# A change to a kernel

A Trainium2 kernel in Tile. Each change is traced through the code before it is run; then its result is given, and at the end why.

## The inputs

From the reference program:

~~~python
D_MODEL = 1024
BATCH = 1
SEQ = 256
DEPTH = 2
N_A = (DEPTH + 1) // 2
N_B = DEPTH // 2
HEAD_DIM = 64
A_GROUPS = 3
A_HEADS_PER_GROUP = 5
A_HEADS = A_GROUPS * A_HEADS_PER_GROUP
A_WIDTH = A_HEADS * HEAD_DIM
DILATED_PATTERNS = ((128, 1), (512, 4), (2048, 16))
QUERY_BLOCK = 128
ROT_DIM = HEAD_DIM // 4
ROPE_THETA = 500000.0
NEG_INF = -1e30
CHUNK = 128
GMLP_HALF = 2 * D_MODEL
GMLP_GROUPS = 8
N_EXPERT_GROUPS = 4
EXPERTS_PER_GROUP = 4
N_EXPERTS = N_EXPERT_GROUPS * EXPERTS_PER_GROUP
TOP_K_INNER = 2
D_EXPERT = 256
EPS = 1e-6
kernel_name = "hybrid_dilated_attn_gmlp_hmoe_encoder"
_drawn_inputs = setup_inputs
def setup_inputs(seed: int = 0) -> dict:
    key = jax.random.key(seed)
    ks = jax.random.split(key, 24)
    f32 = jnp.float32
    def nrm(k, shape, fan_in, s=1.0):
        return jax.random.normal(k, shape, f32) * (s * fan_in ** -0.5)
    def gain(k, shape):
        return 1.0 + 0.02 * jax.random.normal(k, shape, f32)
    D = D_MODEL
    return {
        "x": jax.random.normal(ks[0], (BATCH, SEQ, D), f32),
        "c": jax.random.normal(ks[1], (BATCH, D), f32),
        "norm_mix": gain(ks[2], (DEPTH, D)),
        "norm_ffn": gain(ks[3], (DEPTH, D)),
        "w_ada": nrm(ks[4], (DEPTH, D, 6 * D), D, 0.5),
        "b_ada": 0.01 * jax.random.normal(ks[5], (DEPTH, 6 * D), f32),
        "a_w_qkv": nrm(ks[6], (N_A, D, 3 * A_WIDTH), D),
        "a_w_o": nrm(ks[7], (N_A, A_WIDTH, D), A_WIDTH),
        "b_w_in": nrm(ks[8], (N_B, D, 2 * GMLP_HALF), D),
        "b_v_gain": gain(ks[9], (N_B, GMLP_HALF)),
        "b_w_s": nrm(ks[10], (N_B, GMLP_GROUPS, CHUNK, CHUNK), CHUNK),
        "b_b_s": 1.0 + 0.01 * jax.random.normal(ks[11], (N_B, GMLP_GROUPS, CHUNK), f32),
        "b_w_o": nrm(ks[12], (N_B, GMLP_HALF, D), GMLP_HALF),
        "r_w_group": nrm(ks[13], (DEPTH, D, N_EXPERT_GROUPS), D),
        "r_b_group": 0.01 * jax.random.normal(ks[14], (DEPTH, N_EXPERT_GROUPS), f32),
        "r_w_expert": nrm(ks[15], (DEPTH, N_EXPERT_GROUPS, D, EXPERTS_PER_GROUP), D),
        "r_b_expert": 0.01 * jax.random.normal(ks[16], (DEPTH, N_EXPERT_GROUPS, EXPERTS_PER_GROUP), f32),
        "e_w_gate": nrm(ks[17], (DEPTH, N_EXPERTS, D, D_EXPERT), D),
        "e_w_up": nrm(ks[18], (DEPTH, N_EXPERTS, D, D_EXPERT), D),
        "e_w_down": nrm(ks[19], (DEPTH, N_EXPERTS, D_EXPERT, D), D_EXPERT),
        "final_norm": gain(ks[20], (D,)),
    }
def setup_inputs(seed=0):
    import zlib
    import numpy as np
    out = dict(_drawn_inputs(seed))
    spreads = {}
    factors = {'norm_mix': 4.728,
     'norm_ffn': 3.771,
     'b_ada': 2.864,
     'b_v_gain': 8.0,
     'b_b_s': 8.0,
     'r_b_group': 5.013,
     'r_b_expert': 8.0,
     'final_norm': 2.951}
    for name, (base, spread) in spreads.items():
        noise = np.random.default_rng([zlib.crc32(name.encode()), seed]).standard_normal(out[name].shape)
        drawn = base * np.exp(spread * noise) if base else spread * noise
        out[name] = __import__('jax').numpy.asarray(drawn.astype(out[name].dtype))
    for name, factor in factors.items():
        out[name] = (out[name] * factor).astype(out[name].dtype)
    return out
~~~

## The kernel

This version passes the check below. Parts that the changes do not touch are left out, as marked.

~~~python
from contextlib import ExitStack
import concourse.bass as bass
import concourse.tile as tile
from concourse import mybir
from concourse._compat import with_exitstack
F32 = mybir.dt.float32
F32R = mybir.dt.float32r
BF16 = mybir.dt.bfloat16
I32 = mybir.dt.int32
U32 = mybir.dt.uint32
AF = mybir.ActivationFunctionType
OP = mybir.AluOpType
AX = mybir.AxisListType
PSUM = bass.MemoryType.PSUM
P = 128
D = 1024
T = 256
DC = D // P
NB = T // P
NH = 15
HD = 64
NE = 16
CAP = 64
NEG = -1e30
EPS = 1e-6
POS = (0, 2, 1)
W8, W4, K1 = 16, 8, 10
C_ID, C_TRI, C_IOTA, C_I4, C_COS, C_SIN, C_FOLD, C_N = 0, 128, 256, 320, 324, 340, 356, 388
K_B, K_NORM, K_VG, K_N = 0, 96, 128, 144
@with_exitstack
def encoder(ctx: ExitStack, tc: tile.TileContext, a: dict, out: bass.AP, dbg=None):
    nc = tc.nc
    ctx.enter_context(tc.manual_schedule())
    const = ctx.enter_context(tc.tile_pool(name="const", bufs=1))
    w8 = ctx.enter_context(tc.tile_pool(name="w8", bufs=W8))
    w4 = ctx.enter_context(tc.tile_pool(name="w4", bufs=W4))
    k1 = ctx.enter_context(tc.tile_pool(name="k1", bufs=K1))
    sm = ctx.enter_context(tc.tile_pool(name="sm", bufs=3))
    ps = ctx.enter_context(tc.tile_pool(name="ps", bufs=1, space=PSUM))
    def big(name, shape=(P, 2048), dt=F32):
        return w8.tile(list(shape), dt, name=name, tag="w8")
    def mid(name, shape=(P, D), dt=F32):
        return w4.tile(list(shape), dt, name=name, tag="w4")
    def small(name, shape=(P, T), dt=F32):
        return k1.tile(list(shape), dt, name=name, tag="k1")
    def warm(n):
        p = bank("warm")
        for _ in range(n):
            mm(p, zeros[:, 0:P], zeros, start=True, stop=True)
    def load(name, src, shape=(P, 2048)):
        t = big(name, shape)
        nc.sync.dma_start(t, src)
        return t
    def bank(name, shape=(P, 512)):
        return ps.tile(list(shape), F32, name=name, tag="b", bufs=4)
    def bank2(name, shape=(P, 1024)):
        return ps.tile(list(shape), F32, name=name, tag="s", bufs=2)
    mm = nc.tensor.matmul
    V, S, G = nc.vector, nc.scalar, nc.gpsimd
    def rows(src, n):
        return bass.AP(tensor=src.tensor, offset=src.offset, ap=[[0, P], [1, n]])
    X = [const.tile([P, D], F32, name=f"X{b}") for b in range(NB)]
    cact = const.tile([P, D], F32, name="cact")
    cst = const.tile([P, C_N], F32, name="cst")
# ... lines 65 to 68 left out
    cols = const.tile([P, K_N], F32, name="cols")
    nc.scalar.dma_start(cols, a["cols"])
    bp1 = const.tile([P, 96], F32, name="bp1")
    wr = const.tile([P, 2, DC, 32], F32, name="wr")
    rb = const.tile([P, 40], F32, name="rb")
    ident = cst[:, C_ID:C_ID + P]
    iota = cst[:, C_IOTA:C_IOTA + CAP]
    iota4 = cst[:, C_I4:C_I4 + 4]
    junk = const.tile([P, D], BF16, name="junk")
    nhalf = const.tile([P, 1], F32, name="nhalf")
    G.memset(nhalf, -0.5)
    tri = const.tile([P, P], BF16, name="tri")
    G.tensor_copy(tri, cst[:, C_TRI:C_TRI + P])
    ones = const.tile([P, P], BF16, name="ones")
    G.memset(ones, 1.0)
    zeros = const.tile([P, 512], BF16, name="zeros")
    G.memset(zeros, 0.0)
    LG = const.tile([P, NB, 8], F32, name="LG")
    G.memset(LG, NEG)
    LS = const.tile([P, NB, 8], F32, name="LS")
    G.memset(LS, NEG)
    modc = [const.tile([P, 48], F32, name=f"modc{l}") for l in range(2)]
    GS = {}
    ada_next = [0]
    gt = {}
    def ada_cols(l, i):
        if i < 8:
            return (i, 8 + i)
        if i < 12:
            return (16 + 2 * (i - 8), 17 + 2 * (i - 8))
        if i < 20:
            return (24 + i - 12, 32 + i - 12)
        return (40 + 2 * (i - 20), 41 + 2 * (i - 20))
    def gains(l, f, j0, j1):
        if (l, f) not in GS:
            GS[l, f] = (const.tile([P, DC], F32, name=f"G{l}{f}"), const.tile([P, DC], F32, name=f"B{l}{f}"))
        g, b = GS[l, f]
        sh, sc = (24, 32) if f else (0, 8)
        kb = K_B + 48 * l
        kn = K_NORM + 16 * l + 8 * f
        for j in [slice(j0, j1)]:
            o = lambda base: slice(base + j0, base + j1)
            V.tensor_tensor(g[:, j], modc[l][:, o(sc)], bp1[:, o(48 * l + sc)], op=OP.add)
            V.tensor_tensor(g[:, j], g[:, j], cols[:, o(kn)], op=OP.mult)
            V.tensor_tensor(b[:, j], modc[l][:, o(sh)], cols[:, o(kb + sh)], op=OP.add)
    def row_gate(l, f):
        c0 = 40 if f else 16
        col = sm.tile([P, DC], F32, name="gcol")
        V.tensor_tensor(col, modc[l][:, c0:c0 + 8], cols[:, K_B + 48 * l + c0:K_B + 48 * l + c0 + 8], op=OP.add)
        g = const.tile([P, D], F32, name=f"gt{l}{f}", tag="gt", bufs=2)
        for h in range(2):
            p = bank("pgt", (P, 4, P))
            for j in range(4):
                nc.tensor.transpose(p[:, j, :], col[:, 4 * h + j:4 * h + j + 1].to_broadcast([P, P]), ident)
            S.activation(g[:, h * 512:(h + 1) * 512], p.rearrange("p a b -> p (a b)"), AF.Copy)
        gt[l, f] = g
    def ada(n):
        for _ in range(n):
            if ada_next[0] >= 48:
                return
            l, i = divmod(ada_next[0], 24)
            ada_next[0] += 1
            ada_tile(l, i, load("wada", a["w_ada"][l, i]))
            if i == 7 and l > 0:
                gains(l, 0, 0, 8)
            elif i == 19:
                gains(l, 1, 0, 8)
    def ada_tile(l, i, w):
        for h, c in enumerate(ada_cols(l, i)):
            V.scalar_tensor_tensor(junk, w[:, h * D:(h + 1) * D], 1.0, cact, op0=OP.mult, op1=OP.mult,
                                   accum_out=modc[l][:, c:c + 1])
    def rstd_of(src, b):
        ss = sm.tile([P, 2], F32, name="ss")
        S.activation(junk, src, AF.Square, scale=1.0 / 32.0, accum_out=ss[:, 0:1])
        V.tensor_scalar_add(ss[:, 1:2], ss[:, 0:1], EPS)
        r = sm.tile([P, 1], F32, name="rstd")
        G.tensor_tensor(r, ss[:, 1:2], nhalf, op=OP.pow)
        return r
    def transpose_rows(xn, b, evac):
        for h in range(2):
            p = bank("ptr", (P, 4, P))
            for j in range(4):
                nc.tensor.transpose(p[:, j, :], xn[:, (4 * h + j) * P:(4 * h + j + 1) * P], ident)
            evac(b, h, p)
    def split(w, n, eng, m=P):
        hi, lo = mid("whi", dt=F32R), mid("wlo", dt=F32R)
        S.activation(hi[:m, :n], w, AF.Copy)
        eng.tensor_tensor(lo[:m, :n], w, hi[:m, :n].bitcast(F32), op=OP.subtract)
        return hi, lo
    def residual(y, g, b):
        t = mid("rt")
        for n in range(2):
            sl = slice(n * 512, (n + 1) * 512)
            V.tensor_tensor(t[:, sl], y[:, sl], g[:, sl], op=OP.mult)
            (V if n else G).tensor_tensor(X[b][:, sl], X[b][:, sl], t[:, sl], op=OP.add)
    RT = {}
    def router_prep(l):
        g, bb = GS[l, 1]
        wg = const.tile([P, DC, 32], F32, name="wg", tag="wg", bufs=1)
        V.tensor_tensor(wg, wr[:, l], g[:, :, None].to_broadcast([P, DC, 32]), op=OP.mult)
        p = bank("plb", (P, 20))
        for k in range(DC):
            mm(p, bb[:, k:k + 1].to_broadcast([P, P]), wr[:, l, k, 0:20], start=(k == 0), stop=(k == 7))
        lb = sm.tile([P, 20], F32, name="lb", bufs=1)
        V.tensor_tensor(lb, p, rb[:, 20 * l:20 * l + 20], op=OP.add)
        RT[l] = (wg, lb)
    def three(x, w):
        return ((x[0], w[0]), (x[0], w[1]), (x[1], w[0]))
    def attention():
# ... lines 178 to 183 left out
        def evac(b, h, p):
            o = xnT[:, 4 * h:4 * h + 4, b * P:(b + 1) * P]
            if h:
                V.tensor_copy(o, p)
            else:
                S.activation(o, p, AF.Copy)
# ... lines 190 to 195 left out
        def acc(b, n):
            return pq[b, n][:, :480] if n < 2 else pk[b][:, (n - 2) * 512:(n - 2) * 512 + 480]
        def project(o, j, w):
            for b in range(NB):
                for i, (x_, w_) in enumerate(three(hx, w)):
                    for n in range(2):
                        mm(o(b, n), x_[:, j, b * P:(b + 1) * P], w_[:, n * 480:(n + 1) * 480],
                           start=(j == 0 and i == 0), stop=(j == 7 and i == 2))
# ... lines 204 to 219 left out
        QK = [big("QK", (P, 30, HD)) for b in range(NB)]
# ... lines 221 to 229 left out
        VV = big("VV", (P, NB, 960))
        QT = [big("QT", (P, 8, T)) for _ in range(2)]
        def rope(b):
            r1, r2 = QK[b][:, :, 0:8], QK[b][:, :, 8:16]
            cos = cst[:, None, C_COS + 8 * b:C_COS + 8 * b + 8].to_broadcast([P, 30, 8])
            sin = cst[:, None, C_SIN + 8 * b:C_SIN + 8 * b + 8].to_broadcast([P, 30, 8])
            t = mid("rope", (P, 4, 30, 8))
            V.tensor_tensor(t[:, 0], r1, cos, op=OP.mult)
            V.tensor_tensor(t[:, 1], r2, sin, op=OP.mult)
            V.tensor_tensor(t[:, 2], r2, cos, op=OP.mult)
            V.tensor_tensor(t[:, 3], r1, sin, op=OP.mult)
            V.tensor_tensor(r1, t[:, 0], t[:, 1], op=OP.subtract)
            V.tensor_tensor(r2, t[:, 2], t[:, 3], op=OP.add)
        def turn_qk(b, u):
            p = bank2("pT", (P, 8, P))
            for c in range(8):
                w = P if c < 7 else HD
                src = QK[b].rearrange("p h d -> p (h d)")[:, u * 960 + c * P:u * 960 + c * P + w]
                nc.tensor.transpose(p[:w, c, :], src, ident)
            sl = slice(b * P, (b + 1) * P)
            S.activation(QT[u][:, 0:7, sl], p[:, 0:7, :], AF.Copy)
            V.tensor_copy(QT[u][:HD, 7, sl], p[:HD, 7, :])
# ... lines 252 to 275 left out
        def score(s):
            h, qb = divmod(s, 2)
            p = bank2("pS")
            for g in range(3):
                i = 3 * h + g
                r = slice((i % 2) * HD, (i % 2) * HD + HD)
                mm(p[:, POS[g] * T:(POS[g] + 1) * T], QT[0][r, i // 2, qb * P:(qb + 1) * P], QT[1][r, i // 2, :],
                   start=True, stop=True)
            return p
        def soften(s, p):
            e = mid("prob", (P, 768))
            mn = sm.tile([P, 1], F32, name="mn")
            V.tensor_tensor_reduce(e, p[:, :768], mask[:, s % 2, :], -0.125, -NEG, OP.add, OP.min, mn)
            tot[s] = sm.tile([P, 1], F32, name="tot")
            S.activation(e, e, AF.Exp, bias=mn, scale=-1.0, accum_out=tot[s])
            prob[s] = e
        def normalise(s):
            ri = sm.tile([P, 1], F32, name="ri")
            V.reciprocal(ri, tot.pop(s))
            V.tensor_scalar_mul(prob[s], prob[s], ri)
        def turn(s):
            h, qb = divmod(s, 2)
            if qb == 0:
                PT[h] = big("PT", (P, 6, T))
            e = prob.pop(s)
            for u in range(2):
                p = bank("pP", (P, 3, P))
                for c in range(3):
                    k = (3 * u + c) * P
                    nc.tensor.transpose(p[:, c, :], e[:, k:k + P], ident)
                S.activation(PT[h][:, 3 * u:3 * u + 3, qb * P:(qb + 1) * P], p, AF.Copy)
# ... lines 307 to 321 left out
        def load_wo(i):
            if i < 3:
                wo[i] = load("wo", a["w_o"][2 * i * P:(2 * i + 2) * P, :].rearrange("(k p) d -> p k d", p=P), (P, 2, D))
            else:
                wo[i] = big("wo", (P, 2, D))
                nc.sync.dma_start(wo[i][:, 0, :], a["w_o"][6 * P:7 * P, :])
                nc.sync.dma_start(wo[i][:HD, 1, :], a["w_o"][7 * P:7 * P + HD, :])
        def split_wo(c):
            m = P if c < 7 else HD
            return split(wo[c // 2][:m, c % 2, :], D, G, m)
# ... lines 332 to 362 left out
        for b in range(NB):
            for c in (6, 7):
                proj_out(y, b, ox, ws[c], c, P if c < 7 else HD, False, c == 7)
            residual(y[b], gt[0, 0], b)
    def proj_out(y, b, x, w, c, m, first, last):
        for i, (x_, w_) in enumerate(three(x, w)):
            for n in range(2):
                mm(y[b][:, n * 512:(n + 1) * 512], x_[:m, c, b * P:(b + 1) * P], w_[:m, n * 512:(n + 1) * 512],
                   start=(first and i == 0), stop=(last and i == 2))
    def gating():
        g, bb = GS[1, 0]
        hx = (big("hhi", (P, DC, T), F32R), big("hlo", (P, DC, T), F32R))
        rs = [rstd_of(X[b], b) for b in range(NB)]
        xn = [mid("xn") for b in range(NB)]
        for b in range(NB):
            V.tensor_scalar_mul(xn[b], X[b], rs[b])
        def evac(b, h, p):
            t = mid("hk", (P, 4, P))
            for j in range(4):
                k = 4 * h + j
                if j % 2:
                    S.activation(t[:, j, :], p[:, j, :], AF.Identity, bias=bb[:, k:k + 1], scale=g[:, k:k + 1])
                else:
                    V.tensor_scalar(t[:, j, :], p[:, j, :], g[:, k:k + 1], bb[:, k:k + 1],
                                    op0=OP.mult, op1=OP.add)
            o = hx[0][:, 4 * h:4 * h + 4, b * P:(b + 1) * P]
            S.activation(o, t, AF.Copy)
            V.tensor_tensor(hx[1][:, 4 * h:4 * h + 4, b * P:(b + 1) * P], t, o.bitcast(F32), op=OP.subtract)
        for b in range(NB):
            transpose_rows(xn[b], b, evac)
        win, ws = {}, {}
        def fetch(i):
            if i < 32:
                t = i // 2
                if i % 2 == 0:
                    win[t] = load("win", a["w_in"][t])
                ws[i] = split(win[t][:, (i % 2) * D:(i % 2 + 1) * D], D, G)
                if i % 2:
                    del win[t]
        wo, wos = {}, {}
        def fetch_o(c):
            if c < 16:
                if c % 2 == 0:
                    wo[c // 2] = load("bwo", a["b_wo"][c // 2], (P, 2, D))
                wos[c] = split(wo[c // 2][:, c % 2, :], D, G)
        vv = [big("vv") for b in range(NB)]
        st = [sm.tile([P, 4, 6], F32, name="bst") for b in range(NB)]
        fetch(0)
        fetch(1)
        for n in range(4):
            pv = [bank("pvv") for b in range(NB)]
            for q in range(4):
                i = 4 * n + q
                fetch(i + 2)
                w = ws.pop(i)
                for b in range(NB):
                    for k in range(2):
                        kc = 2 * q + k
                        for u, (x_, w_) in enumerate(three(hx, w)):
                            mm(pv[b], x_[:, kc, b * P:(b + 1) * P], w_[:, k * 512:(k + 1) * 512],
                               start=(kc == 0 and u == 0), stop=(kc == 7 and u == 2))
            for b in range(NB):
                S.activation(vv[b][:, n * 512:(n + 1) * 512], pv[b], AF.Gelu)
                V.bn_stats(st[b][:, n, :], vv[b][:, n * 512:(n + 1) * 512])
            ada(2)
        for b in range(NB):
            mv = sm.tile([P, 2], F32, name="bmv")
            V.bn_aggr(mv, st[b].rearrange("p a b -> p (a b)"))
            r = sm.tile([P, 2], F32, name="lrs")
            V.tensor_scalar_add(r[:, 0:1], mv[:, 1:2], EPS)
            G.tensor_tensor(r[:, 1:2], r[:, 0:1], nhalf, op=OP.pow)
            V.tensor_scalar(vv[b], vv[b], mv[:, 0:1], r[:, 1:2], op0=OP.subtract, op1=OP.mult)
        wb = big("wb", (P, 2, 8, P))
        wsb, bsb = wb[:, 0], wb[:, 1]
        nc.sync.dma_start(wsb, a["w_s"])
        nc.sync.dma_start(bsb, rows(a["b_s"], D))
        gx = ([big("ghi", (P, 8, T), F32R) for _ in range(2)], [big("glo", (P, 8, T), F32R) for _ in range(2)])
        uT = {}
        def gate_chunk(c):
            p = bank("pvs", (P, T))
            for b in range(NB):
                mm(p[:, b * P:(b + 1) * P], vv[b][:, c * P:(c + 1) * P], wsb[:, c // 2, :], start=True, stop=True)
            t = small("gch", (P, NB, P))
            V.scalar_tensor_tensor(t, p.rearrange("p (b q) -> p b q", b=NB), cols[:, K_VG + c:K_VG + c + 1],
                                   bsb[:, c // 2:c // 2 + 1, :].to_broadcast([P, NB, P]), op0=OP.mult, op1=OP.add)
            tf = t.rearrange("p b q -> p (b q)")
            V.tensor_tensor(tf, tf, uT[c // 4][:, c % 4, :], op=OP.mult)
            hi = gx[0][c // 8][:, c % 8, :]
            S.activation(hi, tf, AF.Copy)
            V.tensor_tensor(gx[1][c // 8][:, c % 8, :], tf, hi.bitcast(F32), op=OP.subtract)
        for n in range(4):
            pu = [bank("pu", (P, 2, T)) for _ in range(2)]
            for q in range(4):
                i = 16 + 4 * n + q
# ... lines 457 to 460 left out
                for k in range(2):
                    kc = 2 * q + k
                    for f in range(4):
                        for u, (x_, w_) in enumerate(three(hx, w)):
                            mm(pu[f // 2][:, f % 2, :], w_[:, k * 512 + f * P:k * 512 + (f + 1) * P], x_[:, kc, :],
                               start=(kc == 0 and u == 0 and f % 2 == 0), stop=(kc == 7 and u == 2),
                               skip_group_check=True)
                if n > 0:
                    gate_chunk(4 * (n - 1) + q)
            uT[n] = mid("uT", (P, 4, T))
            for u in range(2):
                S.activation(uT[n][:, 2 * u:2 * u + 2, :], pu[u], AF.Gelu)
            ada(1)
        y = [bank2("y") for b in range(NB)]
        for c in range(16):
# ... lines 476 to 478 left out
            if 2 <= c < 5:
                gate_chunk(11 + c)
            xg = (gx[0][c // 8], gx[1][c // 8])
            for b in range(NB):
                if c < 14:
# ... lines 484 to 494 left out
    def experts(l):
        g, bb = GS[l, 1]
# ... lines 497 to 518 left out
        L = sm.tile([P, NB, 16], F32, name="L", bufs=1)
        for b in range(NB):
            mm(pt[:, b, :], lt[:, b * P:(b + 1) * P], cst[:, C_FOLD:C_FOLD + 32], start=True, stop=True)
        for b in range(NB):
            V.scalar_tensor_tensor(LG[:, b, 0:4], pt[:, b, 0:4], rs[b], lb[:, 0:4], op0=OP.mult, op1=OP.add)
        for b in range(NB):
            V.scalar_tensor_tensor(L[:, b, :], pt[:, b, 4:20], rs[b], lb[:, 4:20], op0=OP.mult, op1=OP.add)
        xnf = big("xnf", (P, NB, D))
        xhi = big("xhi", (P, NB, D), F32R)
        xlo = big("xlo", (P, NB, D), F32R)
        for b in range(NB):
            S.activation(xnf[:, b, :], X[b], AF.Copy, scale=rs[b])
            S.activation(xhi[:, b, :], X[b], AF.Copy, scale=rs[b])
            G.tensor_tensor(xlo[:, b, :], xnf[:, b, :], xhi[:, b, :].bitcast(F32), op=OP.subtract)
        m8 = sm.tile([P, 2, NB, 8], F32, name="m8", bufs=1)
        i8 = sm.tile([P, 2, NB, 8], U32, name="i8", bufs=1)
        for b in range(NB):
            V.max(m8[:, 0, b, :], LG[:, b, :])
        for b in range(NB):
            V.max_index(i8[:, 0, b, :], m8[:, 0, b, :], LG[:, b, :])
        fi = sm.tile([P, 3, NB], F32, name="fi", bufs=1)
        V.tensor_copy(fi[:, 0, :], i8[:, 0, :, 0])
        ohg = sm.tile([P, NB, 4], F32, name="ohg", bufs=1)
        i4 = iota4[:, None, :].to_broadcast([P, NB, 4])
        V.tensor_tensor(ohg, i4, fi[:, 0, :, None].to_broadcast([P, NB, 4]), op=OP.is_equal)
        tmp = sm.tile([P, NB, 4, 4], F32, name="tmp", bufs=1)
        for b in range(NB):
            V.tensor_tensor(tmp[:, b], L[:, b, :].rearrange("p (g e) -> p e g", e=4),
                            ohg[:, b, None, :].to_broadcast([P, 4, 4]), op=OP.mult)
        V.tensor_reduce(LS[:, :, 0:4], tmp, axis=AX.X, op=OP.add)
        for b in range(NB):
            V.max(m8[:, 1, b, :], LS[:, b, :])
        for b in range(NB):
            V.max_index(i8[:, 1, b, :], m8[:, 1, b, :], LS[:, b, :])
        V.tensor_copy(fi[:, 1:3, :], i8[:, 1, :, 0:2].rearrange("p b k -> p k b"))
        oh = sm.tile([P, 2, NB, 4], F32, name="oh", bufs=1)
        for k in range(2):
            V.tensor_tensor(oh[:, k], i4, fi[:, 1 + k, :, None].to_broadcast([P, NB, 4]), op=OP.is_equal)
        ain = sm.tile([P, NB, 4], F32, name="ain", bufs=1)
        V.tensor_tensor(ain, oh[:, 0], oh[:, 1], op=OP.add)
        a16 = sm.tile([P, NB, 4, 4], BF16, name="a16", bufs=1)
        for b in range(NB):
            V.tensor_tensor(a16[:, b], ohg[:, b, :, None].to_broadcast([P, 4, 4]),
                            ain[:, b, None, :].to_broadcast([P, 4, 4]), op=OP.mult)
        af = a16.rearrange("p b g e -> p b (g e)")
        pr = bank("pr", (P, NB, NE))
        mm(pr[:, 0, :], tri, af[:, 0, :], start=True, stop=True)
        mm(pr[:, 1, :], ones, af[:, 0, :], start=True, stop=False)
        mm(pr[:, 1, :], tri, af[:, 1, :], start=False, stop=True)
        rk = sm.tile([P, NB, NE], F32, name="rk", bufs=1)
        V.tensor_tensor(rk, pr, af, op=OP.mult)
        sel = big("sel", (P, NB, NE, CAP), F32R)
        for h in range(2):
            for b in range(NB):
                es = slice(8 * h, 8 * h + 8)
                V.tensor_tensor(sel[:, b, es, :], iota[:, None, :].to_broadcast([P, 8, CAP]),
                                rk[:, b, es, None].to_broadcast([P, 8, CAP]), op=OP.is_equal)
        z = sm.tile([P, NB, 5], F32, name="z", bufs=1)
        V.tensor_tensor(z[:, :, 0:4], LG[:, :, 0:4], m8[:, 0, :, 0:1].to_broadcast([P, NB, 4]), op=OP.subtract)
        V.tensor_tensor(z[:, :, 4:5], m8[:, 1, :, 1:2], m8[:, 1, :, 0:1], op=OP.subtract)
        S.activation(z, z, AF.Exp)
        dn = sm.tile([P, 2, NB], F32, name="dn", bufs=1)
        V.tensor_reduce(dn[:, 0, :], z[:, :, 0:4], axis=AX.X, op=OP.add)
        V.tensor_scalar_add(dn[:, 1, :], z[:, :, 4], 1.0)
        V.reciprocal(dn, dn)
        V.tensor_tensor(dn[:, 0, :], dn[:, 0, :], dn[:, 1, :], op=OP.mult)
        V.tensor_tensor(dn[:, 1, :], dn[:, 0, :], z[:, :, 4], op=OP.mult)
        for k in range(2):
            V.tensor_tensor(oh[:, k], oh[:, k], dn[:, k, :, None].to_broadcast([P, NB, 4]), op=OP.mult)
        V.tensor_tensor(oh[:, 0], oh[:, 0], oh[:, 1], op=OP.add)
        gate = sm.tile([P, NB, 4, 4], F32, name="gate", bufs=1)
        for b in range(NB):
            V.tensor_tensor(gate[:, b], ohg[:, b, :, None].to_broadcast([P, 4, 4]),
                            oh[:, 0, b, None, :].to_broadcast([P, 4, 4]), op=OP.mult)
        gf = gate.rearrange("p b g e -> p b (g e)")
        sg = big("sg", (P, NB, NE, CAP))
        for h in range(4):
            for b in range(NB):
                es = slice(4 * h, 4 * h + 4)
                G.tensor_tensor(sg[:, b, es, :], sel[:, b, es, :].bitcast(F32),
                                gf[:, b, es, None].to_broadcast([P, 4, CAP]), op=OP.mult)
        pc = bank("pc", (P, NE))
        for b in range(NB):
            mm(pc, ones, af[:, b, :], start=(b == 0), stop=(b == 1))
        mc = sm.tile([P, 2, 8], F32, name="mc", bufs=1)
        V.tensor_reduce(mc[:, 0, :], pc.rearrange("p (q e) -> p q e", e=2), axis=AX.X, op=OP.max)
        nx = sm.tile([P, 8], I32, name="nx", bufs=1)
        V.tensor_scalar(mc[:, 1, :], mc[:, 0, :], CAP + 0.5, None, op0=OP.is_gt)
        V.scalar_tensor_tensor(mc[:, 1, :], mc[:, 0, :], 2 * CAP + 0.5, mc[:, 1, :], op0=OP.is_gt, op1=OP.add)
        V.scalar_tensor_tensor(nx, mc[:, 0, :], 3 * CAP + 0.5, mc[:, 1, :], op0=OP.is_gt, op1=OP.add)
        self_ = sel.rearrange("p b e c -> p b (e c)")
        sgf = sg.rearrange("p b e c -> p b (e c)")
        xeT, wts, pgu = {}, {}, {}
        def gather(q, part=None):
            if not part:
                xeT[q] = big("xeT", (P, DC, T))
            for h in range(4) if part is None else (2 * part, 2 * part + 1):
                p = bank("pg", (P, 2, T))
                for u in range(2):
                    d = 2 * h + u
                    for b in range(NB):
                        for xi, x_ in enumerate((xhi, xlo)):
                            mm(p[:, u, :], x_[:, b, d * P:(d + 1) * P], self_[:, b, q * T:(q + 1) * T],
                               start=(b == 0 and xi == 0), stop=(b == 1 and xi == 1), skip_group_check=True)
                for u in range(2):
                    d = 2 * h + u
                    if u:
                        S.activation(xeT[q][:, d, :], p[:, u, :], AF.Identity, bias=bb[:, d:d + 1],
                                     scale=g[:, d:d + 1])
                    else:
                        V.tensor_scalar(xeT[q][:, d, :], p[:, u, :], g[:, d:d + 1], bb[:, d:d + 1],
                                        op0=OP.mult, op1=OP.add)
        def weights(p, part):
            if part == 0:
                wts[p] = {}
                for k2 in range(2):
                    for e in range(2):
                        wts[p][e, k2] = load("wgu", a["e_gu"][l, 2 * p + e, k2])
            else:
                for e in range(2):
                    wts[p][e] = load("wdn", a["e_dn"][l, 2 * p + e], (P, 2, D))
        def gate_up(p, o, x, c0, k0, k1):
            for k in range(k0, k1):
                for e in range(2):
                    mm(o[e * CAP:(e + 1) * CAP, :], x[:, k, c0 + e * CAP:c0 + (e + 1) * CAP],
                       wts[p][e, k // 4][:, (k % 4) * 512:(k % 4 + 1) * 512], start=(k == 0), stop=(k == 7),
                       skip_group_check=True)
        def slots(src):
            t = bank("pst", (P, T))
            for b in range(NB):
                nc.tensor.transpose(t[:, b * P:(b + 1) * P], src(b), ident)
            gs_ = sm.tile([P, 1], F32, name="gs", bufs=4)
            S.activation(junk[:, :T], t, AF.Copy, accum_out=gs_)
            st = small("ST", dt=F32R)
            V.tensor_scalar(st, t, 0.0, None, op0=OP.is_gt)
            return gs_, st
        def activate(o, gs_):
            s = small("silu")
            S.activation(s, o[:, 0:T], AF.Silu)
            V.scalar_tensor_tensor(s, o[:, T:2 * T], gs_, s, op0=OP.mult, op1=OP.mult)
            return s
        def turn(s):
            t = bank("pat", (P, 2, P))
            for f in range(2):
                nc.tensor.transpose(t[:, f, :], s[:, f * P:(f + 1) * P], ident)
            o = small("atT", (P, 2, P))
            V.tensor_copy(o, t)
            return o
        def down(p, at):
            hi, lo = mid("yhi", dt=F32R), mid("ylo", dt=F32R)
            for n in range(2):
                t = bank("pd")
                for f in range(2):
                    for e in range(2):
                        mm(t[e * CAP:(e + 1) * CAP, :], at[:, f, e * CAP:(e + 1) * CAP],
                           wts[p][e][:, f, n * 512:(n + 1) * 512], start=(f == 0), stop=(f == 1),
                           skip_group_check=True)
                sl = slice(n * 512, (n + 1) * 512)
                S.activation(hi[:, sl], t, AF.Copy)
                V.tensor_tensor(lo[:, sl], t, hi[:, sl].bitcast(F32), op=OP.subtract)
            return hi, lo
        y = [bank2("y") for b in range(NB)]
        def scatter(st, Y, first, last):
            for b in range(NB):
                for xi in range(2):
                    for n in range(2):
                        mm(y[b][:, n * 512:(n + 1) * 512], st[:, b * P:(b + 1) * P],
                           Y[xi][:, n * 512:(n + 1) * 512], start=(first and xi == 0),
                           stop=(last and xi == 1), skip_group_check=True)
        def extra(p):
            v = nc.values_load(nx[0:1, p:p + 1], min_val=0, max_val=3)
            with tc.If(v > 0):
                rx = sm.tile([P, NB, 2], F32, name="rx", bufs=1)
                V.tensor_copy(rx, rk[:, :, 2 * p:2 * p + 2])
                with tc.For_i(0, v, 1):
                    V.tensor_scalar_add(rx, rx, -float(CAP))
                    sx = small("sx", (P, NB, 2, CAP), F32R)
                    gx = small("gx", (P, NB, 2, CAP))
                    for b in range(NB):
                        V.tensor_tensor(sx[:, b], iota[:, None, :].to_broadcast([P, 2, CAP]),
                                        rx[:, b, :, None].to_broadcast([P, 2, CAP]), op=OP.is_equal)
                        V.tensor_tensor(gx[:, b], sx[:, b].bitcast(F32),
                                        gf[:, b, 2 * p:2 * p + 2, None].to_broadcast([P, 2, CAP]), op=OP.mult)
                    sxf = sx.rearrange("p b e c -> p b (e c)")
                    gxf = gx.rearrange("p b e c -> p b (e c)")
                    xe = mid("xe", (P, DC, P))
                    for d in range(DC):
                        t = bank("pgx", (P, P))
                        for b in range(NB):
                            for xi, x_ in enumerate((xhi, xlo)):
                                mm(t, x_[:, b, d * P:(d + 1) * P], sxf[:, b, :], start=(b == 0 and xi == 0),
                                   stop=(b == 1 and xi == 1))
                        V.tensor_scalar(xe[:, d, :], t, g[:, d:d + 1], bb[:, d:d + 1], op0=OP.mult, op1=OP.add)
                    gs_, st = slots(lambda b: gxf[:, b, :])
                    o = bank("pgux")
                    gate_up(p, o, xe, 0, 0, 8)
                    scatter(st, down(p, turn(activate(o, gs_))), False, False)
        gather(0)
        nxt = slots(lambda b: sgf[:, b, 0:P])
        for b in range(NB):
            for n in range(2):
                mm(y[b][:, n * 512:(n + 1) * 512], zeros[:, 0:P], zeros, start=True, stop=False,
                   skip_group_check=True)
        prev = None
        weights(0, 0)
        for p in range(8):
            gs_, st = nxt
            weights(p, 1)
            pgu[p] = bank("pgu")
            gate_up(p, pgu[p], xeT[p // 2], (p % 2) * P, 0, 8)
            act = activate(pgu[p], gs_)
            if p + 1 < 8:
                nxt = slots(lambda b: sgf[:, b, (p + 1) * P:(p + 2) * P])
            if p < 6:
                gather(p // 2 + 1, p % 2)
            at = turn(act)
            if prev:
                scatter(*prev, False, False)
            prev = (st, down(p, at))
            if p < 7:
                weights(p + 1, 0)
            extra(p)
            if p == 5:
                row_gate(l, 1)
        scatter(*prev, False, True)
        for b in range(NB):
            residual(y[b], gt[l, 1], b)
    attention()
    if dbg: dbg("X_attn", X)
    experts(0)
# ... lines 749 to 753 left out
    fn = const.tile([P, D], F32, name="fn", tag="gt", bufs=2)
    nc.scalar.dma_start(fn, rows(a["final_norm"], D))
    for b in range(NB):
        r = rstd_of(X[b], b)
        o = big("o", (P, D))
        V.scalar_tensor_tensor(o, X[b], r, fn, op0=OP.mult, op1=OP.mult)
        nc.sync.dma_start(out[b * P:(b + 1) * P, :], o)
def _layout(np, i):
    f = lambda n: np.asarray(i[n])
    ada = f("w_ada").transpose(0, 2, 1).reshape(2, 6, DC, P, D)
    tiles = []
    for s in (0, 3):
        tiles.append(np.stack([ada[:, s], ada[:, s + 1]], axis=3))
        tiles.append(ada[:, s + 2].reshape(2, 4, 2, P, D).transpose(0, 1, 3, 2, 4))
    w_ada = np.concatenate(tiles, axis=1).reshape(2, 24, P, 2 * D)
    perm = [g * 5 + h for h in range(5) for g in range(3)]
    qkv = f("a_w_qkv")[0].reshape(D, 3, NH, HD)[:, :, perm, :].reshape(DC, P, 3, NH * HD)
    w_qk = qkv[:, :, 0:2].reshape(DC, P, 2 * NH * HD)
    w_v = qkv[:, :, 2].reshape(4, 2, P, NH * HD).transpose(0, 2, 1, 3)
    w_o = f("a_w_o")[0].reshape(NH, HD, D)[perm].reshape(NH * HD, D)
# ... lines 774 to 776 left out
    b_wo = f("b_w_o")[0].reshape(8, 2, P, D).transpose(0, 2, 1, 3)
    gu = np.stack([f("e_w_gate"), f("e_w_up")], axis=3).reshape(2, NE, 2, 4, P, 512)
    e_gu = gu.transpose(0, 1, 2, 4, 3, 5).reshape(2, NE, 2, P, 2048)
    e_dn = f("e_w_down").reshape(2, NE, 2, P, D).transpose(0, 1, 3, 2, 4).reshape(2, NE, P, 2048)
    w_r = np.zeros((P, 2, DC, 32), np.float32)
    w_r[..., 0:4] = f("r_w_group").reshape(2, DC, P, 4).transpose(2, 0, 1, 3)
    w_r[..., 4:20] = f("r_w_expert").transpose(0, 2, 1, 3).reshape(2, DC, P, 16).transpose(2, 0, 1, 3)
    rb = np.concatenate([f("r_b_group"), f("r_b_expert").reshape(2, 16)], axis=1).reshape(1, 40)
    col = lambda v, n: v.reshape(n, P).T
    cols = np.concatenate([col(f("b_ada").reshape(-1), 96)]
                          + [col(f(n)[l], DC) for l in range(2) for n in ("norm_mix", "norm_ffn")]
# ... lines 788 to 807 left out
def kernel(**inputs):
    import numpy as np
    import concourse.bacc as bacc
    from concourse.bass_utils import run_bass_kernel_spmd
    arrays = _layout(np, inputs)
    nc = bacc.Bacc("TRN2", target_bir_lowering=False, num_devices=1)
    a = {n: nc.dram_tensor(n, v.shape, F32, kind="ExternalInput").ap() for n, v in arrays.items()}
    out = nc.dram_tensor("out", (T, D), F32, kind="ExternalOutput").ap()
    with tile.TileContext(nc) as tc:
        encoder(tc, a, out)
    r = run_bass_kernel_spmd(nc, [arrays], core_ids=[0])
    return r.results[0]["out"].reshape(1, T, D)
~~~

## The check

Each version is built for the chip and then run in the instruction-level simulator with its race detector on. The run must end, and the outputs must be finite and agree with the reference within bounds. A version can fail by a data race, a semaphore race, a deadlock, NaN or inf, wrong values, a read of memory that it has not written, or a refusal by the build. The simulator fills memory that was never written with NaN and refuses most reads of bytes that still belong to an earlier tile. Tile gives a tile its slot at its first write; tiles of one tag take their slots in the order in which the code first writes them, while other ready work may be reordered; a deadlock over slots is found when the kernel is built.

## Change 1, to the kernel above

~~~diff
--- before.py
+++ after.py
@@ -20,11 +20,12 @@
 NH = 15
 HD = 64
 NE = 16
-CAP = 64
+CAP = 32
+SL = 2 * CAP
 NEG = -1e30
 EPS = 1e-6
 POS = (0, 2, 1)
-W8, W4, K1 = 16, 8, 10
+W8, W4, K1 = 16, 8, 8
 C_ID, C_TRI, C_IOTA, C_I4, C_COS, C_SIN, C_FOLD, C_N = 0, 128, 256, 320, 324, 340, 356, 388
 K_B, K_NORM, K_VG, K_N = 0, 96, 128, 144
 @with_exitstack
@@ -83,6 +84,11 @@
     G.memset(ones, 1.0)
     zeros = const.tile([P, 512], BF16, name="zeros")
     G.memset(zeros, 0.0)
+    sg = [const.tile([P, NB, 2, SL], F32, name=f"sg{i}") for i in range(3)]
+    for t in sg:
+        G.memset(t, 0.0)
+    sx = const.tile([P, NB, 2, SL], F32R, name="sx")
+    G.memset(sx.bitcast(F32), 0.0)
     LG = const.tile([P, NB, 8], F32, name="LG")
     G.memset(LG, NEG)
     LS = const.tile([P, NB, 8], F32, name="LS")
@@ -406,6 +412,7 @@
                     wo[c // 2] = load("bwo", a["b_wo"][c // 2], (P, 2, D))
                 wos[c] = split(wo[c // 2][:, c % 2, :], D, G)
         vv = [big("vv") for b in range(NB)]
+        gx = ([big("ghi", (P, 8, T), F32R) for _ in range(2)], [big("glo", (P, 8, T), F32R) for _ in range(2)])
         st = [sm.tile([P, 4, 6], F32, name="bst") for b in range(NB)]
         fetch(0)
         fetch(1)
@@ -436,7 +443,6 @@
         wsb, bsb = wb[:, 0], wb[:, 1]
         nc.sync.dma_start(wsb, a["w_s"])
         nc.sync.dma_start(bsb, rows(a["b_s"], D))
-        gx = ([big("ghi", (P, 8, T), F32R) for _ in range(2)], [big("glo", (P, 8, T), F32R) for _ in range(2)])
         uT = {}
         def gate_chunk(c):
             p = bank("pvs", (P, T))
@@ -562,12 +568,11 @@
                             ain[:, b, None, :].to_broadcast([P, 4, 4]), op=OP.mult)
         af = a16.rearrange("p b g e -> p b (g e)")
         pr = bank("pr", (P, NB, NE))
-        mm(pr[:, 0, :], tri, af[:, 0, :], start=True, stop=True)
-        mm(pr[:, 1, :], ones, af[:, 0, :], start=True, stop=False)
-        mm(pr[:, 1, :], tri, af[:, 1, :], start=False, stop=True)
+        for b in range(NB):
+            mm(pr[:, b, :], tri, af[:, b, :], start=True, stop=True)
         rk = sm.tile([P, NB, NE], F32, name="rk", bufs=1)
         V.tensor_tensor(rk, pr, af, op=OP.mult)
-        sel = big("sel", (P, NB, NE, CAP), F32R)
+        sel = mid("sel", (P, NB, NE, CAP), F32R)
         for h in range(2):
             for b in range(NB):
                 es = slice(8 * h, 8 * h + 8)
@@ -591,43 +596,39 @@
             V.tensor_tensor(gate[:, b], ohg[:, b, :, None].to_broadcast([P, 4, 4]),
                             oh[:, 0, b, None, :].to_broadcast([P, 4, 4]), op=OP.mult)
         gf = gate.rearrange("p b g e -> p b (g e)")
-        sg = big("sg", (P, NB, NE, CAP))
-        for h in range(4):
+        def weigh(p):
+            t = sg[p % 3]
+            es = slice(2 * p, 2 * p + 2)
             for b in range(NB):
-                es = slice(4 * h, 4 * h + 4)
-                G.tensor_tensor(sg[:, b, es, :], sel[:, b, es, :].bitcast(F32),
-                                gf[:, b, es, None].to_broadcast([P, 4, CAP]), op=OP.mult)
-        pc = bank("pc", (P, NE))
-        for b in range(NB):
-            mm(pc, ones, af[:, b, :], start=(b == 0), stop=(b == 1))
+                G.tensor_tensor(t[:, b, :, b * CAP:(b + 1) * CAP], sel[:, b, es, :].bitcast(F32),
+                                gf[:, b, es, None].to_broadcast([P, 2, CAP]), op=OP.mult)
+            return t
+        pc = bank("pc", (P, NB, NE))
+        mm(pc, ones, af, start=True, stop=True)
+        mb = sm.tile([P, NB, 8], F32, name="mb", bufs=1)
+        V.tensor_reduce(mb, pc.rearrange("p b (q e) -> p b q e", e=2), axis=AX.X, op=OP.max)
         mc = sm.tile([P, 2, 8], F32, name="mc", bufs=1)
-        V.tensor_reduce(mc[:, 0, :], pc.rearrange("p (q e) -> p q e", e=2), axis=AX.X, op=OP.max)
+        V.tensor_tensor(mc[:, 0, :], mb[:, 0, :], mb[:, 1, :], op=OP.max)
         nx = sm.tile([P, 8], I32, name="nx", bufs=1)
         V.tensor_scalar(mc[:, 1, :], mc[:, 0, :], CAP + 0.5, None, op0=OP.is_gt)
         V.scalar_tensor_tensor(mc[:, 1, :], mc[:, 0, :], 2 * CAP + 0.5, mc[:, 1, :], op0=OP.is_gt, op1=OP.add)
         V.scalar_tensor_tensor(nx, mc[:, 0, :], 3 * CAP + 0.5, mc[:, 1, :], op0=OP.is_gt, op1=OP.add)
-        self_ = sel.rearrange("p b e c -> p b (e c)")
-        sgf = sg.rearrange("p b e c -> p b (e c)")
         xeT, wts, pgu = {}, {}, {}
-        def gather(q, part=None):
-            if not part:
-                xeT[q] = big("xeT", (P, DC, T))
-            for h in range(4) if part is None else (2 * part, 2 * part + 1):
-                p = bank("pg", (P, 2, T))
-                for u in range(2):
-                    d = 2 * h + u
-                    for b in range(NB):
-                        for xi, x_ in enumerate((xhi, xlo)):
-                            mm(p[:, u, :], x_[:, b, d * P:(d + 1) * P], self_[:, b, q * T:(q + 1) * T],
-                               start=(b == 0 and xi == 0), stop=(b == 1 and xi == 1), skip_group_check=True)
-                for u in range(2):
-                    d = 2 * h + u
-                    if u:
-                        S.activation(xeT[q][:, d, :], p[:, u, :], AF.Identity, bias=bb[:, d:d + 1],
-                                     scale=g[:, d:d + 1])
-                    else:
-                        V.tensor_scalar(xeT[q][:, d, :], p[:, u, :], g[:, d:d + 1], bb[:, d:d + 1],
-                                        op0=OP.mult, op1=OP.add)
+        def gather(o, d0, d1):
+            for d in range(d0, d1):
+                if d % 4 == 0:
+                    xeT[o, d // 4] = big("xeT", (P, 4, 8, SL))
+                p = bank("pg", (P, 8, SL))
+                for b in range(NB):
+                    for xi, x_ in enumerate((xhi, xlo)):
+                        mm(p[:, :, b * CAP:(b + 1) * CAP], x_[:, b, d * P:(d + 1) * P],
+                           sel[:, b, 8 * o:8 * o + 8, :], start=(b == 0 and xi == 0), stop=(xi == 1),
+                           skip_group_check=True)
+                t = xeT[o, d // 4][:, d % 4]
+                if d % 2:
+                    S.activation(t, p, AF.Identity, bias=bb[:, d:d + 1], scale=g[:, d:d + 1])
+                else:
+                    V.tensor_scalar(t, p, g[:, d:d + 1], bb[:, d:d + 1], op0=OP.mult, op1=OP.add)
         def weights(p, part):
             if part == 0:
                 wts[p] = {}
@@ -637,16 +638,15 @@
             else:
                 for e in range(2):
                     wts[p][e] = load("wdn", a["e_dn"][l, 2 * p + e], (P, 2, D))
-        def gate_up(p, o, x, c0, k0, k1):
-            for k in range(k0, k1):
+        def gate_up(p, o, x):
+            for k in range(DC):
                 for e in range(2):
-                    mm(o[e * CAP:(e + 1) * CAP, :], x[:, k, c0 + e * CAP:c0 + (e + 1) * CAP],
-                       wts[p][e, k // 4][:, (k % 4) * 512:(k % 4 + 1) * 512], start=(k == 0), stop=(k == 7),
-                       skip_group_check=True)
+                    mm(o[e * SL:(e + 1) * SL, :], x(k, e), wts[p][e, k // 4][:, (k % 4) * 512:(k % 4 + 1) * 512],
+                       start=(k == 0), stop=(k == 7), skip_group_check=True)
         def slots(src):
             t = bank("pst", (P, T))
             for b in range(NB):
-                nc.tensor.transpose(t[:, b * P:(b + 1) * P], src(b), ident)
+                nc.tensor.transpose(t[:, b * P:(b + 1) * P], src[:, b].rearrange("p e c -> p (e c)"), ident)
             gs_ = sm.tile([P, 1], F32, name="gs", bufs=4)
             S.activation(junk[:, :T], t, AF.Copy, accum_out=gs_)
             st = small("ST", dt=F32R)
@@ -670,7 +670,7 @@
                 t = bank("pd")
                 for f in range(2):
                     for e in range(2):
-                        mm(t[e * CAP:(e + 1) * CAP, :], at[:, f, e * CAP:(e + 1) * CAP],
+                        mm(t[e * SL:(e + 1) * SL, :], at[:, f, e * SL:(e + 1) * SL],
                            wts[p][e][:, f, n * 512:(n + 1) * 512], start=(f == 0), stop=(f == 1),
                            skip_group_check=True)
                 sl = slice(n * 512, (n + 1) * 512)
@@ -692,54 +692,72 @@
                 V.tensor_copy(rx, rk[:, :, 2 * p:2 * p + 2])
                 with tc.For_i(0, v, 1):
                     V.tensor_scalar_add(rx, rx, -float(CAP))
-                    sx = small("sx", (P, NB, 2, CAP), F32R)
-                    gx = small("gx", (P, NB, 2, CAP))
+                    gx = small("gx", (P, NB, 2, SL))
                     for b in range(NB):
-                        V.tensor_tensor(sx[:, b], iota[:, None, :].to_broadcast([P, 2, CAP]),
+                        V.tensor_tensor(sx[:, b, :, b * CAP:(b + 1) * CAP], iota[:, None, :].to_broadcast([P, 2, CAP]),
                                         rx[:, b, :, None].to_broadcast([P, 2, CAP]), op=OP.is_equal)
+                    for b in range(NB):
                         V.tensor_tensor(gx[:, b], sx[:, b].bitcast(F32),
-                                        gf[:, b, 2 * p:2 * p + 2, None].to_broadcast([P, 2, CAP]), op=OP.mult)
+                                        gf[:, b, 2 * p:2 * p + 2, None].to_broadcast([P, 2, SL]), op=OP.mult)
                     sxf = sx.rearrange("p b e c -> p b (e c)")
-                    gxf = gx.rearrange("p b e c -> p b (e c)")
-                    xe = mid("xe", (P, DC, P))
-                    for d in range(DC):
-                        t = bank("pgx", (P, P))
+                    xr = mid("xr")
+                    for n in range(2):
+                        t = bank("pgx")
                         for b in range(NB):
                             for xi, x_ in enumerate((xhi, xlo)):
-                                mm(t, x_[:, b, d * P:(d + 1) * P], sxf[:, b, :], start=(b == 0 and xi == 0),
+                                mm(t, sxf[:, b, :], x_[:, b, n * 512:(n + 1) * 512], start=(b == 0 and xi == 0),
                                    stop=(b == 1 and xi == 1))
-                        V.tensor_scalar(xe[:, d, :], t, g[:, d:d + 1], bb[:, d:d + 1], op0=OP.mult, op1=OP.add)
-                    gs_, st = slots(lambda b: gxf[:, b, :])
+                        if n:
+                            V.tensor_copy(xr[:, n * 512:(n + 1) * 512], t)
+                        else:
+                            S.activation(xr[:, n * 512:(n + 1) * 512], t, AF.Copy)
+                    xe = mid("xe", (P, DC, P))
+                    for h in range(2):
+                        t = bank("pxe", (P, 4, P))
+                        for j in range(4):
+                            nc.tensor.transpose(t[:, j, :], xr[:, (4 * h + j) * P:(4 * h + j + 1) * P], ident)
+                        for j in range(4):
+                            d = 4 * h + j
+                            if j % 2:
+                                S.activation(xe[:, d, :], t[:, j, :], AF.Identity, bias=bb[:, d:d + 1],
+                                             scale=g[:, d:d + 1])
+                            else:
+                                V.tensor_scalar(xe[:, d, :], t[:, j, :], g[:, d:d + 1], bb[:, d:d + 1],
+                                                op0=OP.mult, op1=OP.add)
+                    gs_, st = slots(gx)
                     o = bank("pgux")
-                    gate_up(p, o, xe, 0, 0, 8)
+                    gate_up(p, o, lambda k, e: xe[:, k, e * SL:(e + 1) * SL])
                     scatter(st, down(p, turn(activate(o, gs_))), False, False)
-        gather(0)
-        nxt = slots(lambda b: sgf[:, b, 0:P])
+        weights(0, 0)
+        gather(0, 0, 8)
+        nxt = slots(weigh(0))
+        sgn = weigh(1)
         for b in range(NB):
             for n in range(2):
                 mm(y[b][:, n * 512:(n + 1) * 512], zeros[:, 0:P], zeros, start=True, stop=False,
                    skip_group_check=True)
         prev = None
-        weights(0, 0)
         for p in range(8):
             gs_, st = nxt
+            pgu[p] = bank("pgu")
+            gate_up(p, pgu[p], lambda k, e: xeT[p // 4, k // 4][:, k % 4, 2 * (p % 4) + e, :])
             weights(p, 1)
-            pgu[p] = bank("pgu")
-            gate_up(p, pgu[p], xeT[p // 2], (p % 2) * P, 0, 8)
+            if p < 7:
+                weights(p + 1, 0)
+            extra(p)
             act = activate(pgu[p], gs_)
             if p + 1 < 8:
-                nxt = slots(lambda b: sgf[:, b, (p + 1) * P:(p + 2) * P])
-            if p < 6:
-                gather(p // 2 + 1, p % 2)
+                nxt = slots(sgn)
+                if p + 2 < 8:
+                    sgn = weigh(p + 2)
+            if p < 4:
+                gather(1, 2 * p, 2 * p + 2)
+            if p == 5:
+                row_gate(l, 1)
             at = turn(act)
             if prev:
                 scatter(*prev, False, False)
             prev = (st, down(p, at))
-            if p < 7:
-                weights(p + 1, 0)
-            extra(p)
-            if p == 5:
-                row_gate(l, 1)
         scatter(*prev, False, True)
         for b in range(NB):
             residual(y[b], gt[l, 1], b)
~~~

### Trace

1. Hunks in order.
- Constants: `CAP` 64→32, `SL`=64, `K1` 10→8 (tag k1).
- const gains `sg[0..2]` (F32) and `sx` (F32R), each [P,2,2,64], 1024 B, zeroed on GpSimd.
- `gating`: the `gx` tile() calls move up (tag w8).
- `pr`: one `tri` matmul per block, no carry from block 0.
- `sel` moves from w8 to w4, [P,2,16,32].
- `weigh(p)` replaces the big `sg`; `pc` becomes per block; new `mb`; `gather` fills `xeT[o, d//4]` through bank `pg` [P,8,64].
- `gate_up` and `down` index by `SL`; `slots` rearranges its tile to `(e c)`.
- `extra`: const `sx`, new `xr` (w4), banks `pgx`, `pxe`.
- Main loop: `extra(p)` now sits between `gate_up` and `activate`; weight loads, `gather`, `row_gate` move.

2. `gx` in `gating`. A slot comes at the first write, which is still in `gate_chunk`: `S.activation(hi, tf, AF.Copy)` for the `ghi` tiles, the subtract after it for the `glo` tiles. The move alters no slot order.

3. Ranks. `pr[:, b, :]` both use `start=True, stop=True`; the second clears the bank's bits but not block 0's data, and nothing accumulates afterwards. A rank is now within a block, at most 128. Can the passes cover it? The main pass takes 32 and `nx` counts `> 32.5`, `> 64.5`, `> 96.5`, at most 3 more: 4×32 = 128. `pc` = `ones`ᵀ·`af` gives [P,2,16] counts in one matmul of 32 columns; `mb` takes the max over an expert pair, `mc[:, 0, :]` the max over blocks. `iota` is `cst[:, 256:288]`, the first half of the old range; its values are set in the left-out part of `_layout`. Every token with a rank has a pass.

4. `gather` and the written-bits. Bank `pg` is 8×64×4 = 2048 B. For one d: (b0,hi) `start=True` writes columns e·64+0..31; (b0,lo) adds; (b1,hi) has `start=False` on columns e·64+32..63. Does it add onto stale data? The Trainium skill, "PSUM — Partial Sum Buffer", states that a first matmul clears the bits of the whole bank on the quadrants it writes, that a strided output sets bits only on the columns it addresses, and that a matmul without the flag overwrites where the bit is clear. M=128 covers four quadrants, so (b1,hi) overwrites and (b1,lo) adds. All 512 columns are written before the evacuation reads `p`. Operands `xhi`, `xlo`, `sel` are all F32R; the moving size is 8×32 = 256.

5. Slot layout. `xeT[o, d//4][:, d%4]` is [P,8,64], column b·32+c. `gate_up` reads `xeT[p // 4, k // 4][:, k % 4, 2 * (p % 4) + e, :]`: p=0 experts 0,1 of o=0; p=5 local 2,3 of o=1, that is experts 10,11 = 2p, 2p+1; p=7 local 6,7. Output partition is e·64+b·32+c. `weigh` writes `t[:, b, :, b * CAP:(b + 1) * CAP]`, and `slots` transposes `(e c)` to partition e·64+b·32+c, the same index. The other block's half stays at the memset zero, since no line writes it. `gather(1, 2p, 2p+2)` for p=0..3 writes d=0..7 before the first read at p=4; `xeT[1,0]` is made at d=0, `xeT[1,1]` at d=4.

6. `sg` rotation. `weigh(0)`→sg0, read at once; `weigh(1)`→sg1. p=0: `slots(sg1)`, `weigh(2)`→sg2. p=1: `slots(sg2)`, `weigh(3)`→sg0. p=5: `slots(sg0)` holding pair 6, `weigh(7)`→sg1. p=6: `slots(sg1)`. No buffer is rewritten before its read in program order, and Tile tracks the write-after-read. GpSimd touches SBUF only here.

7. w8 slots, 16. Live before `extra(p)`: `xhi`, `xlo`, 4 `wgu` and 2 `wdn` of p, 4 `wgu` of p+1, plus `xeT`. p=0: 2 `xeT`, total 14. p=1, p=2: 3 `xeT`, 15. After `extra(2)` four `wgu` free and `xeT[1,1]` takes one. p=3: 4 `xeT`, 16, and `xeT[0,*]` free once `gate_up(3)` ends. p≥4: 14; p=7: 10. The `wdn` of p−1 were last read by `down(p−1)`, earlier in the code. `extra` makes no w8 tile. The peak fits exactly, on the printed lines.

8. w4, k1, gs across `extra(p)`. w4 outside: `sel` (2×16×32×4 = 4096 B, the slot size), `yhi`, `ylo` of `prev`; inside `xr`, `xe`, `yhi`, `ylo`: 7 of 8. k1 outside: `ST` of p and of p−1; inside `gx`, `ST`, `silu`, `atT`: 6 of 8. `gs`: one outside, one inside, of 4. Uses of `small` in the left-out parts of `attention` and `experts` cannot be counted.

9. PSUM tag b, 4 slots. New: `pgu[p]` stays live through `extra(p)`, as `activate(pgu[p], gs_)` follows it. Does the body need four at once? `pgx` frees at its copy, `pxe` at its four evacuations, `pst` after `gs_` and `st`, `pgux` at `activate`, `pat` at its copy, `pd` after hi/lo. No bank's release waits on a later bank, so three slots are enough. `pgu`'s group is complete before the block, and the body's `start=True` matmuls hit other banks.

10. `extra` values. Trip 1: `rx` = rank−32, so ranks 33..64 match; trip 3: ranks 97..128. `sx[:, b, :, b*32:(b+1)*32]` is rewritten each trip; `gx[:, b]` and the `pgx` matmuls read all 64 columns, the other half coming from `G.memset(sx.bitcast(F32), 0.0)`. `mm(t, sxf[:, b, :], x_[...512])` gives [128 slots, 512], one bank, one group of four with `start` on the first. Two halves fill `xr`; eight transposes give [d, slot]; `g`, `bb` apply per partition d. `wts[p][e]` come from `weights(p, 1)`, now just before `extra(p)`. `scatter` adds into `y`, opened by the `zeros` matmuls ahead of the loop. Empty slots carry `gs_`=0 and a zero row of `st`. VectorE and ScalarE both read `pxe`; Tile serialises two engines on one bank.

11. Legality of `sx`. Half of an F32R matmul operand is written through an F32 view. Zero is the same bits either way. Whether the build demands a float32r producer the Trainium skill does not say; this stays an open risk of refusal.

12. SBUF. Change: +4096 (const) −2048 (k1) +64 (`mb`), about +2.1 KiB. Pools: 131072+32768+8192 = 172032. Printed const tiles are about 34700 with the new ones, about 206700 before `sm`, against ≈212992 usable. `mask` and other tiles are made in left-out lines, so the total cannot be closed.

13. Weighing. No printed line gives a certain fault: indices agree, passes cover 128 ranks, slot counts fit (w8 at 16 of 16). Remaining risks, all open rather than shown: a refusal over the `sx` memset or SBUF space, then a slot deadlock from tiles in left-out lines. The riskiest new access is the `start=False` write to block 1's columns of `pg`, closed by `start=(b == 0 and xi == 0)` clearing the whole bank. The version is expected to pass.

Verdict before the run: it passes the check (chance of passing: 64 in 100).

### Result

The version deadlocked.

~~~text
DeadlockException: Deadlock detected!
Tile pgx_1571 (needed by I-1549, BassTileConditionalBlock from kernel.py::690) is waiting for a slot of tag 'b' of pool 'ps' (bufs=4); only 1 of that tag's slots is held (by pgu_1506), but this control-flow block can't start until as many are free as its body uses.
If the tiles on a line above must be live at the same time, raise bufs= for their tag or give some of them another tag.
  line 834, in kernel: with tile.TileContext(nc) as tc:
~~~

## Trying a fix

The message says that `pgx_1571`, needed by the conditional block, waits for a slot of tag 'b' in pool 'ps' (bufs=4), with one slot held by `pgu_1506`; the block starts only when as many are free as its body uses. The body makes nine such tiles: two `pgx`, two `pxe`, `pst`, `pgux`, `pat` and two `pd`. It therefore uses all four slots, whatever step 9's count of banks live at once. The change moved `extra(p)` between `gate_up` and `act = activate(pgu[p], gs_)`. The block waits for `pgu`, whose release needs the later `activate`. A repair must read `pgu` before the block. Moving `activate` up supplies that and keeps the early block and loads; more `bufs` would exceed eight banks, since tag s takes four.

~~~diff
--- before.py
+++ after.py
@@ -745,6 +745,6 @@
             if p < 7:
                 weights(p + 1, 0)
+            act = activate(pgu[p], gs_)
             extra(p)
-            act = activate(pgu[p], gs_)
             if p + 1 < 8:
                 nxt = slots(sgn)
~~~

With both reads of `pgu` ahead of the block, no tag b tile stays live across it, so four slots are free. The new cost is `silu` held across it: k1 has two `ST` and one `silu` outside plus `gx`, `ST`, `silu`, `atT` inside, 7 of 8. Tag w4 stays at 7 of 8, and w8 peaks at 16 without body tiles. What remains is a fault hidden so far, above all a refusal of the F32 memset of `sx`; passing is more likely than not. Chance of passing: 74 in 100.

The patched version passed the check.

The run confirms that the patched version builds without the deadlock and passes the check; it was not run on a chip. The patch cures the fault for the check and gives up the place of `activate` after `extra(p)`, so the block can no longer go ahead of it. "A repair must read `pgu` before the block" is false: a body reworked to share three tag `b` tiles would leave `pgu` its slot.

## Why change 1 failed

The message states the deciding rule: a control-flow block "can't start until as many are free as its body uses". Tile schedules an `If` block as a discrete unit; the counting rule comes from the message.

In the kernel before the change, the body made even more tiles of that tag, thirteen, with eight `pgx` among them. It was safe because `extra(p)` stood after `activate` and `down`, so no `b` tile was live across the block.

On a chip. The build stops while the instructions are being ordered, so no program exists and nothing reaches a chip.

The trace in hindsight. Step 9 went wrong. It saw that "`pgu[p]` stays live through `extra(p)`" and asked whether the body needs four banks at once, then closed it with "No bank's release waits on a later bank, so three slots are enough." That treats the body of `tc.If` as straight-line code, where slots recycle one at a time. It assumed, without checking, that this block can start with one of the four slots of tag `b` held. The kernel before the change entered the block with no `b` tile live, so its pass was no evidence for that.

Step 13 carried the error forward: "No printed line gives a certain fault" and "slot counts fit" are false for tag `b`. It did name a slot deadlock, but looked for it in left-out lines, while the printed ones bring it about.

Step 8 counted by distinct tiles, the measure step 9 dropped, and its counts hold for the failing version. In the patched version `silu` of pair p is also held across the block, so k1 goes from 6 to 7 of 8. The open risks of steps 11 and 12 did not occur: the patch leaves the `sx` memset and the SBUF use alone, and the patched version built and passed.

To carry over. When a change moves a `tc.If` or `tc.For_i` block between a tile's write and its last read, count per tag the tiles the body makes, not the peak alive at once, and add the tiles held across the block. Under `manual_schedule`, if the sum exceeds `bufs` while a tile that the body does not use holds a slot, expect a deadlock at build.
